# A change to a kernel

A Trainium2 kernel in raw Bass. Each change is traced through the code before it is run; then its result is given, and at the end why.

## The inputs

From the reference program:

~~~python
D_MODEL = 1024
BATCH = 1
SEQ = 512
DEPTH = 1
DEC_BATCH = 8
DEC_SEQ = 1
PAST_LEN = 2048
PAGE_SIZE = 128
HEAD_DIM = 64
GDN_HEADS = 8
FOX_HEADS = 8
GDN_WIDTH = GDN_HEADS * HEAD_DIM
FOX_WIDTH = FOX_HEADS * HEAD_DIM
MIX_WIDTH = GDN_WIDTH + FOX_WIDTH
CONV_WIDTH = 4
GDN_CHUNK = 64
FOX_BLOCK = 128
PROJ_SPLITS = (GDN_WIDTH, GDN_WIDTH, GDN_WIDTH, GDN_WIDTH, GDN_HEADS, GDN_HEADS, FOX_WIDTH, FOX_WIDTH, FOX_WIDTH, FOX_HEADS)
PROJ_WIDTH = 4 * GDN_WIDTH + 2 * GDN_HEADS + 3 * FOX_WIDTH + FOX_HEADS
PEER_HEADS = 8
N_KEYS = 128
N_EXPERTS = N_KEYS * N_KEYS
PEER_TOPK = 16
PEER_DK_HALF = 128
PEER_BLOCK = 256
N_MOD = 6
EPS = 1e-6
kernel_name = 'hymba_gdn_fox_peer_adaln_step'
~~~

The reference program's inputs, by name, type and shape:

~~~text
x_prompt: float32 [1, 512, 1024]
x_sample: float32 [8, 1, 1024]
cache_k: float32 [1, 160, 128, 8, 64]
cache_v: float32 [1, 160, 128, 8, 64]
cache_logf: float32 [1, 160, 128, 8]
state_conv: float32 [1, 8, 3, 1536]
state_delta: float32 [1, 8, 8, 64, 64]
page_table: int32 [8, 16]
c_prompt: float32 [1, 1024]
c_sample: float32 [8, 1024]
w_mod: float32 [1, 1024, 6144]
b_mod: float32 [1, 6144]
w_in: float32 [1, 1024, 3608]
conv_w: float32 [1, 4, 1536]
a_log: float32 [1, 8]
dt_bias: float32 [1, 8]
gdn_norm_w: float32 [1, 64]
fox_fb: float32 [1, 8]
w_out: float32 [1, 1024, 1024]
peer_wq: float32 [1, 1024, 2048]
peer_subkeys: float32 [1, 8, 2, 128, 128]
peer_u: float32 [1, 16384, 1024]
peer_v: float32 [1, 16384, 1024]
final_norm_w: float32 [1024]
~~~

## The kernel

This version passes the check below. Parts that the changes do not touch are left out, as marked.

~~~python
from contextlib import ExitStack
import concourse.bass as bass
from concourse import mybir
F32 = mybir.dt.float32
U32 = mybir.dt.uint32
I32 = mybir.dt.int32
ALU = mybir.AluOpType
ACT = mybir.ActivationFunctionType
AXX = mybir.AxisListType.X
P = 128
D_MODEL, SEQ, NB = 1024, 512, 8
HEADS, HD = 8, 64
WID = HEADS * HD
PAGES = 16
KT = D_MODEL // P
TILES = SEQ // P
TOK = SEQ + NB
CONV = 3 * WID
TAPS = 4
# ... lines 20 to 26 stand in the diff
def hybrid_decoder_step(nc, a, o):
    ctx = ExitStack()
    with ctx:
        sems = {}
        def S(name):
            if name not in sems:
                sems[name] = ctx.enter_context(nc.semaphore(name))
            return sems[name]
        def sb(name, shape, dt=F32):
            return ctx.enter_context(nc.sbuf_tensor(name, shape, dt))
        def dram(name, shape):
            return nc.dram_tensor(name, shape, F32, kind="Internal").ap()
        ident = sb("ident", [P, P])
        ones = sb("ones", [P, P])
        upper = sb("upper", [P, P])
        lower = sb("lower", [P, P])
# ... lines 43 to 45 left out
        small = sb("small", [P, 1024])
        RING = sb("RING", [P, 3, KT * SLOTW])
        HT = sb("HT", [P, KT, TOK])
        MV = sb("MV", [P, 4, D_MODEL])
        RQ64 = sb("RQ64", [P, 328])
        R1 = sb("R1", [P, 14336])
        R2 = sb("R2", [P, 14700])
        banks = [ctx.enter_context(nc.psum_tensor(f"bank{i}", [P, 512], F32)) for i in range(8)]
        def part(_t, _at, _n, /, **dims):
            v = _t[:, _at:_at + _n]
            if not dims:
                return v
            names = list(dims)
            return v.rearrange(f"row ({' '.join(names)}) -> row {' '.join(names)}", **{k: dims[k] for k in names[1:]})
# ... lines 60 to 62 left out
        FQ = part(R1, 10240, 2048, j=4, t=SEQ)
        FK = part(R1, 12288, 2048, j=4, t=SEQ)
        C9 = R2[:, 0:1024]
        SC9 = R2[:, 1024:2048]
        KO = part(R2, 0, 1024, n=2, c=512)
# ... lines 68 to 86 stand in the diff
        SV = part(R2, 12288, 320, n=5, c=HD)
        QGT_, KB_, KBG_, KG_ = (R2[:, i * 512:(i + 1) * 512] for i in range(4))
# ... lines 89 to 91 left out
        BATCH = [[part(R2, 4096 + b * 3584 + i * 512, 512, m=4, c=P) for i in range(7)] for b in range(2)]
# ... lines 93 to 96 left out
        KG4 = [part(R2, 12652, 2048, g=4, c=512), part(R2, 9216, 2048, g=4, c=512),
               MV[:, 0:2, :].rearrange("p n d -> p (n d)").rearrange("p (g c) -> p g c", g=4), part(R1, 12288, 2048, g=4, c=512),
               MV[:, 2:4, :].rearrange("p n d -> p (n d)").rearrange("p (g c) -> p g c", g=4)]
# ... lines 100 to 106 stand in the diff
            nth = sum(1 for i in range(m + 1) if buffer_of(i) == buffer_of(m))
            eng.wait_ge(S(f"kv_in{buffer_of(m)}"), 64 * nth)
# ... lines 109 to 111 left out
        SC = part(SLOT2, 0, 1088, h=HEADS, b=NB, g=17)
# ... lines 113 to 174 left out
        CW = part(small, 72, 48, j=TAPS, b=12)
        BIAS = part(small, 120, 24, n=3, h=8)
        GATE = part(small, 144, 120, t=5, n=24)
        TAILI = part(small, 264, 36, b=12, n=3)
        BETA = part(small, 300, 40, t=5, h=8)
        G = part(small, 340, 40, t=5, h=8)
# ... lines 181 to 188 stand in the diff
        GC = part(small, 658, 32, t=4, h=8)
# ... lines 190 to 200 left out
        LNB = RQ64[:, 0:64]
        M64 = RQ64[:, 64:128]
        SN = RQ64[:, 128:136]
# ... lines 204 to 208 left out
        def SRAW(g):
            return PS[0:NB, g * 512:(g + 1) * 512]
        def SCONV(g):
            return PSC[0:NB, g * 512:(g + 1) * 512]
        def wide(v, n):
            return v.rearrange("p (m o) -> p m o", o=1).to_broadcast([v.shape[0], v.shape[1], n])
        def FOUR(m):
            return m[:, :].rearrange("p (o c) -> p o c", o=1).to_broadcast([P, 4, P])
        def fox_out(j):
# ... lines 218 to 224 stand in the diff
        pick_d = dram("pick_d", [2, NB * PH, TOPK])
        pools = {"A": [0, 1, 2], "V": [3], "D": [4, 5, 6, 7]}
        taken = {"A": 0, "V": 0, "D": 0}
# ... lines 228 to 230 left out
        def take_bank(job, pool):
            n = taken[pool]
            taken[pool] += 1
            size = len(pools[pool])
            b = pools[pool][n % size]
            if n >= size:
                nc.tensor.wait_ge(S(f"bank{b}_free"), n // size)
            job_of[job] = (b, n // size + 1)
            newest[0] = job
            return banks[b]
        def full_bank(eng, job):
            b, use = job_of[job]
            eng.wait_ge(S(f"bank{b}_full"), use)
            return banks[b]
        def job_done(eng, job):
            b, use = job_of[job]
            eng.wait_ge(S(f"bank{b}_full"), use)
        def job_read(eng, job):
            b, use = job_of[job]
            eng.wait_ge(S(f"bank{b}_free"), use)
        def full(job):
            return S(f"bank{job_of[job][0]}_full")
        def free(job):
            return S(f"bank{job_of[job][0]}_free")
# ... lines 255 to 265 left out
        before = [next((m for m in range(n - 1, -1, -1) if slot_of[m] == slot_of[n]), None) for n in range(len(chunks))]
# ... lines 267 to 271 left out
        def ring_ready(eng, name):
            n = chunk_at[name]
# ... lines 274 to 284 stand in the diff
            return [bb for bb in range(NB) if value_turn(4 * bb + 3) + behind == z]
# ... lines 286 to 328 left out
        def _(pe):
            def mm(out, lhsT, rhs, start=True, stop=True, sem=None, **k):
                i = nc.tensor.matmul(out, lhsT, rhs, start=start, stop=stop, **k)
                if sem is not None:
                    i.then_inc(sem, 1)
                return i
# ... lines 335 to 372 left out
            def samples_out(name, w):
# ... lines 374 to 407 left out
            for t in range(TILES):
# ... lines 409 to 424 stand in the diff
                for t in range(TILES):
                    tr(b[:, t * P:(t + 1) * P], CACT[:, cb % 2, t * P:(t + 1) * P], full(("cvT", cb)) if t == 3 else None)
            for g, name in enumerate(("gq", "gk", "gv")):
                w = ring_ready(pe, name)
                for j in range(4):
                    cb = g * 4 + j
                    project(("cv", cb), "A", lambda k: w[:, k, j * P:(j + 1) * P], lambda k: HT[:, k, 0:SEQ])
                    if cb >= 2:
# ... lines 433 to 440 stand in the diff
                for j in range(4):
                    tr(b[0:3, j * P:(j + 1) * P], TAILI[:, q * 4 + j, :], full(("tail", q)) if j == 3 else None)
            def forget_turns():
                pe.wait_ge(S("logf_pages"), 16)
# ... lines 445 to 450 left out
            def head_of(h):
# ... lines 452 to 464 stand in the diff
                job_read(pe, ("sc", u))
                b = take_bank(("pT", u), "D")
# ... lines 467 to 475 left out
            def forget_sums():
                job_read(pe, ("lp", 0))
                job_read(pe, ("lp", 1))
                for half in range(2):
                    rhs = SLOT2[:, 2112 + half * 512:2112 + half * 512 + 512]
                    b = take_bank(("lsum", half), "D")
                    mm(b[:, :], lower[:, :], rhs, sem=full(("lsum", half)))
                    b = take_bank(("ltot", half), "D")
                    mm(b[:, :], ones[:, :], rhs, sem=full(("ltot", half)))
# ... lines 485 to 488 left out
            def sample_max_spread():
                pe.wait_ge(S("sample_softmax"), 2)
                b = take_bank("smB", "D")
                mm(b[:, 0:64], ones[0:64, :], TDG[0:64, :], sem=full("smB"))
# ... lines 493 to 496 left out
            def head_weights(rows, bb, g):
                at = bb * 17 + g
# ... lines 499 to 540 left out
            def products(i, hb):
                heads = range(hb, HEADS, 2)
                b = take_bank(("dec", i, hb), "D")
                for m, h in enumerate(heads):
                    mm(b[:, m * P:(m + 1) * P], G[:, i, h:h + 1].to_broadcast([P, P]), upper[:, :],
                       sem=full(("dec", i, hb)) if m == 3 else None)
# ... lines 547 to 553 left out
            def solve(i, hb, lv):
                _, AT, AQ, X, Y, M0, M1 = BATCH[hb]
                T = BATCH[hb][0]
# ... lines 557 to 565 left out
                    mm(b[:, m * P:(m + 1) * P], M[:, m, :], X[:, m, :] if lv else ident[:, :], sem=full(("T", i, hb, lv)) if m == 3 else None)
            def solve2(i, hb, lv):
                _, AT, AQ, X, Y, M0, M1 = BATCH[hb]
                T = BATCH[hb][0]
# ... lines 570 to 576 left out
            def state(i):
# ... lines 578 to 600 left out
                for j in range(4):
                    mm(b[:, j * P:(j + 1) * P], KG_[:, j * P:(j + 1) * P], VN[:, 2 * j:2 * j + 2, :].rearrange("p h d -> p (h d)"),
                       sem=full(("dS", i)) if j == 3 else None)
# ... lines 604 to 744 left out
        def _(act):
# ... lines 746 to 764 left out
            def sample_rows(job, col, func, scale=1.0):
# ... lines 766 to 770 left out
                act.sem_inc(free(job), 1)
            cols_done = [0]
            for t in range(4):
                b = full_bank(act, ("fv", t))
                A(VT[:, t, :], b[:, :], ACT.Copy).then_inc(free(("fv", t)), 1)
            sample_rows(("fv", 4), COL_FV, ACT.Copy)
            for name, dst, scale, col in (("fq", FQ, HD ** -0.5, COL_FQ), ("fk", FK, 1.0, COL_FK)):
                sample_rows((name, 4), col, ACT.Copy, scale)
                for j in range(4):
                    b = full_bank(act, (name, j))
                    A(dst[:, j, :], b[:, :], ACT.Copy, scale=scale).then_inc(S(name + "_ready"), 1)
                    act.wait_ge(S(name + "_ready"), j + 1)
                    act.sem_inc(free((name, j)), 1)
# ... lines 784 to 788 left out
            for t0, n, tt in ((0, P, 4), (4, NB, 1)):
                v = GW[0:n, t0:t0 + tt, :]
                A(v, v, ACT.Exp, scale=-1.0).then_inc(S("gate_exp"), 1)
# ... lines 792 to 795 left out
            A(BIAS[:, 2, :], BIAS[:, 2, :], ACT.Exp).then_inc(S("gate_ln"), 1)
            def conv_silu(cb):
                act.wait_ge(S("conv_sum"), cb + 1)
# ... lines 799 to 824 stand in the diff
                A(SQ if i else SQ_FIRST, GT[:, i, 0:1024], ACT.Square).then_inc(S("gdn_sq"), 1)
# ... lines 826 to 828 left out
            for u in range(32):
                w = P * (u % 4 + 1)
                b = full_bank(act, ("sc", u))
                act.wait_ge(S("fox_max"), u + 1)
# ... lines 833 to 839 stand in the diff
                    act.wait_ge(S("sample_softmax"), 3)
                    A(SLOT2[:, 0:1088], SLOT2[:, 0:1088], ACT.Exp).then_inc(S("sexp"), 1)
# ... lines 842 to 845 left out
                if u == SRULE_AT[0] + 2:
                    act.wait_ge(S("srule"), 1)
                    A(SSM[0:64, 4:6], SSM[0:64, 2:4], ACT.Sqrt, bias=EPSB[0:64, :]).then_inc(S("srule_act"), 1)
                    A(SSM[0:64, 6:7], SSM[0:64, 1:2], ACT.Exp).then_inc(S("srule_act"), 1)
            act.wait_ge(S("srule"), 5)
            A(SSM[0:64, 4:5], SSM[0:64, 2:3], ACT.Sqrt, scale=1.0 / HD, bias=EPSB[0:64, :]).then_inc(S("srule_act"), 1)
            def out_roots(i):
                act.wait_ge(S("o_ss"), i + 1)
                A(RQO, RQO, ACT.Sqrt, scale=1.0 / HD, bias=EPSB).then_inc(S("o_root"), 1)
            for i in range(TILES):
                for name, dst in (("q", TQ), ("k", TK), ("kb", TKB), ("qG", TQG)):
                    b = full_bank(act, ("t" + name, i))
                    A(dst, b[:, :].rearrange("p (j c) -> p j c", j=4), ACT.Copy).then_inc(free(("t" + name, i)), 1)
                for hb in range(2):
                    act.wait_ge(S("exponents"), 2 * i + hb + 1)
                    A(BATCH[hb][0], BATCH[hb][0], ACT.Exp).then_inc(S("decay_matrix"), 1)
                for lv in range(1, 7):
                    for hb in range(2):
# ... lines 864 to 866 left out
                        A(BATCH[hb][0], b[:, :].rearrange("p (m c) -> p m c", m=4), ACT.Copy).then_inc(free(("T", i, hb, lv)), 1)
# ... lines 868 to 953 left out
            for e in events:
# ... lines 955 to 967 left out
                if (n, s_) == (25, 6):
                    act.wait_ge(S("sample_picks"), 1)
                    A(GT64[0:64], FV64[0:64], ACT.Exp, bias=MX64[0:64], accum_out=SUM64[0:64]).then_inc(S("sample_exp"), 1)
# ... lines 971 to 974 left out
        def _(dve):
            V = nc.vector
            count = [0]
            def step(ins):
                count[0] += 1
                ins.then_inc(S("dve_steps"), 1)
            def settle():
# ... lines 982 to 988 stand in the diff
            step(V.tensor_tensor(upper[:, :], E, C, ALU.is_le))
            step(V.tensor_tensor(lower[:, :], E, C, ALU.is_gt))
# ... lines 991 to 1005 left out
            def mod_row(j, nth):
# ... lines 1007 to 1016 left out
                dve.sem_inc(free(("mod", j)), 1)
            def norm_sum(x, out, ss):
                V.scalar_tensor_tensor(out, x, 1.0, x, ALU.mult, ALU.mult, accum_out=ss[0]).then_inc(S("sumsq"), 1)
            def norm_apply(nth, x, out, sh, sc, ss):
# ... lines 1021 to 1026 left out
                V.tensor_tensor(out, out, sh, ALU.add).then_inc(S("h_ready"), 1)
# ... lines 1028 to 1053 left out
            def key_group(n):
                dve.wait_ge(S("kprod"), n + 1)
                V.tensor_reduce(SC[:, :, n // 4, (n % 4) * 4:(n % 4) * 4 + 4].rearrange("p h g -> p g h"),
# ... lines 1057 to 1063 stand in the diff
            V.tensor_copy(GATE[0:NB, 4, 0:16], b[0:NB, 64:80]).then_inc(free("gab"), 1)
            job_read(dve, "gab")
# ... lines 1066 to 1074 left out
            for t0, n, tt in both:
                for at, frm in ((0, 0), (8, 16)):
                    v = GATE[0:n, t0:t0 + tt, frm:frm + 8]
                    step(V.scalar_tensor_tensor(GW[0:n, t0:t0 + tt, at:at + 8], v, -1.0, v, ALU.mult, ALU.max))
# ... lines 1079 to 1084 stand in the diff
                step(V.scalar_tensor_tensor(G[0:n, t0:t0 + tt, :], GATE[0:n, t0:t0 + tt, 0:8], 0.0,
                                            GW[0:n, t0:t0 + tt, 0:8], ALU.max, ALU.add))
                step(V.scalar_tensor_tensor(LOGF[0:n, t0:t0 + tt, :], GATE[0:n, t0:t0 + tt, 16:24], 0.0,
                                            GW[0:n, t0:t0 + tt, 8:16], ALU.min, ALU.subtract))
            settle()
            for t0, n, tt in both:
                step(V.reciprocal(BETA[0:n, t0:t0 + tt, :], BETA[0:n, t0:t0 + tt, :]))
                step(V.scalar_tensor_tensor(G[0:n, t0:t0 + tt, :], G[0:n, t0:t0 + tt, :], -1.0,
# ... lines 1093 to 1148 stand in the diff
            conv_tokens(11)
            for q in range(3):
                b = full_bank(dve, ("tail", q))
                V.tensor_copy(TAILO[0:3, q * 512:(q + 1) * 512], b[0:3, :]).then_inc(S("tail_out"), 1)
                dve.wait_ge(S("tail_out"), q + 1)
# ... lines 1154 to 1159 stand in the diff
            def fox_max(u):
                w = P * (u % 4 + 1)
                job_done(dve, ("sc", u))
                V.tensor_reduce(NM[:, u:u + 1], banks[job_of[("sc", u)][0]][:, 0:w], AXX, ALU.max, negate=True)\
# ... lines 1164 to 1179 left out
            def srule_norms():
# ... lines 1181 to 1184 left out
                V.tensor_reduce(SSM[SR, 2:4], t, AXX, ALU.add).then_inc(S("srule"), 1)
# ... lines 1186 to 1213 left out
            def srule_gate():
# ... lines 1215 to 1225 left out
            def forget_after():
                for half in range(2):
                    b = full_bank(dve, ("lsum", half))
                    at = slice(2112 + half * 512, 2624 + half * 512)
# ... lines 1230 to 1240 left out
            def sample_scores():
# ... lines 1242 to 1250 left out
            def sample_max():
# ... lines 1252 to 1255 left out
            def sample_shift():
# ... lines 1257 to 1260 left out
            def sample_exp_sums():
                dve.wait_ge(S("sexp"), 1)
                V.tensor_reduce(M64, flat(SC), AXX, ALU.add).then_inc(S("sample_softmax"), 1)
            def sample_probs():
# ... lines 1265 to 1267 left out
                V.tensor_tensor(flat(SC), flat(SC), wide(SRCP, 17), ALU.mult).then_inc(S("sample_softmax"), 1)
# ... lines 1269 to 1278 left out
            def norm_sums(i):
                v8 = token_heads(i)[2]
                dve.wait_ge(S("gdn_sq"), i + 1)
                V.tensor_reduce(RQ, (SQ if i else SQ_FIRST).rearrange("p (n d) -> p n d", d=HD), AXX, ALU.add).then_inc(S("gdn_ss"), 1)
                step(V.tensor_tensor(v8, v8, wide(BETA[:, i, :], HD), ALU.mult))
            def norm_scale(i):
                q8, k8, _ = token_heads(i)
                dve.wait_ge(S("gdn_root"), i + 1)
                step(V.reciprocal(RQ, RQ))
                settle()
                step(V.tensor_scalar(RQ[:, 0:8], RQ[:, 0:8], HD ** -0.5, None, ALU.mult))
                step(V.tensor_tensor(k8, k8, wide(RQ[:, 8:16], HD), ALU.mult))
                settle()
                step(V.tensor_tensor(q8, q8, wide(RQ[:, 0:8], HD), ALU.mult))
                settle()
# ... lines 1294 to 1300 stand in the diff
                for bb in sample_at(z, 1):
# ... lines 1302 to 1322 left out
            dve.sem_inc(S("state"), 1)
            def out_sums(i):
# ... lines 1325 to 1331 left out
                V.tensor_reduce(RQO, t8, AXX, ALU.add).then_inc(S("o_ss"), 1)
                step(V.tensor_tensor(O8, O8, three(GZ[:, i, :]), ALU.mult))
            def out_scale(i):
# ... lines 1335 to 1337 left out
                settle()
# ... lines 1339 to 1345 stand in the diff
                step(V.tensor_tensor(three(KBG_), k8, wide(NBG[:, i, :], HD), ALU.mult))
# ... lines 1347 to 1351 left out
                for hb in range(2):
                    D, AT, AQ, X, Y, M0, M1 = BATCH[hb]
                    b = full_bank(dve, ("dec", i, hb))
                    V.tensor_tensor(D, b[:, :].rearrange("p (m c) -> p m c", m=4), wide(GC[:, i, hb:8:2], P),
                                    ALU.subtract).then_inc(free(("dec", i, hb)), 1)
                    job_read(dve, ("dec", i, hb))
                    V.tensor_tensor(D, D, FOUR(hide_e), ALU.min).then_inc(S("exponents"), 1)
# ... lines 1359 to 1365 left out
                    dve.sem_inc(S("decay_used"), 1)
                for lv in range(7):
                    sample_heads_at(FOX_STEPS + 7 * i + lv)
                    sample_values_at(FOX_STEPS + 7 * i + lv)
                    for hb in range(2):
                        D, AT, AQ, X, Y, M0, M1 = BATCH[hb]
                        if lv == 0:
                            b = full_bank(dve, ("T", i, hb, 0))
                            V.tensor_tensor(X, FOUR(ident), b[:, :].rearrange("p (m c) -> p m c", m=4), ALU.subtract)\
                                .then_inc(free(("T", i, hb, 0)), 1)
# ... lines 1376 to 1448 left out
            def picks(n, src, fv, eix):
# ... lines 1450 to 1452 left out
                for rnd in range(2):
                    at = slice(rnd * 8, rnd * 8 + 8)
# ... lines 1455 to 1472 left out
                for rnd in range(2):
                    at = slice(rnd * 8, rnd * 8 + 8)
# ... lines 1475 to 1637 left out
        def _(pool):
            nc.gpsimd.iota(ints[:, 0, :], [[0, P]], base=0, channel_multiplier=1).then_inc(S("iota"), 1)
            nc.gpsimd.iota(ints[:, 1, :], [[1, P]], base=0, channel_multiplier=0).then_inc(S("iota"), 1)
            T = nc.gpsimd.tensor_tensor
            n = [0]
            def step(ins):
                n[0] += 1
                ins.then_inc(S("pool_steps"), 1)
                pool.wait_ge(S("pool_steps"), n[0])
            pool.wait_ge(S("tables_in"), 80)
            job_done(pool, last_job[2])
            nc.gpsimd.indirect_dma_start(LG, None, a["cache_logf"][0].rearrange("n p h -> n (p h)"),
                                         bass.IndirectOffsetOnAxis(ap=PTI, axis=0)).then_inc(S("logf_pages"), 16)
            def key_product(n):
                pages_ready(pool, n)
# ... lines 1653 to 1672 stand in the diff
            for u in range(34):
                if u == SRULE_AT[1]:
                    pool.wait_ge(S("srule"), 2)
                    T(SSP[SR], SS0[SR], over_v(SV[SR, 1, :]), ALU.mult).then_inc(S("srule_pool"), 1)
                if u == SRULE_AT[2]:
                    pool.wait_ge(S("srule"), 3)
                    T(SSP[SR], over_v(SV[SR, 1, :]), over_k(SV[SR, 2, :]), ALU.mult).then_inc(S("srule_pool"), 1)
                if u == SRULE_AT[3]:
                    pool.wait_ge(S("srule"), 4)
                    T(SSP[SR], SS0[SR], over_v(SV[SR, 0, :]), ALU.mult).then_inc(S("srule_pool"), 1)
            def mask(i, lv):
                for hb in range(2):
                    AT, M = BATCH[hb][1], BATCH[hb][5 + lv % 2]
# ... lines 1686 to 1693 left out
                    T(M, AT, level[:, lv:lv + 1, :].to_broadcast([P, 4, P]), ALU.mult).then_inc(S(f"level{hb}"), 1)
# ... lines 1695 to 1720 left out
        def _(sp):
            def load(dst, src, sem, **k):
                sp.dma_start(dst, src, **k).then_inc(S(sem), 16)
            stored = {}
            def store(dst, src, sem):
                sp.dma_start(dst, src, allow_slow_non_contiguous=src.shape[-1] == 1).then_inc(S(sem), 16)
                stored[sem] = stored.get(sem, 0) + 16
# ... lines 1728 to 1730 left out
            def chunk(n):
                name, src = chunks[n]
                if before[n] is not None:
                    job_done(sp, last_job[before[n]])
                load(slot(name), src, f"ring{slot_of[n]}_loaded")
            def bmod(j):
                if j >= 2:
                    sp.wait_ge(S("mod_row"), 4 * (j - 1))
                for g in range(4):
                    at = j * 512 + g * P
                    load(BMR(j)[32 * g:32 * g + 9], a["b_mod"][:, at:at + P].to_broadcast([9, P]), f"bmod{j % 2}")
            def mod_store(j):
                sp.wait_ge(S("mod_row"), 4 * (j + 1))
                for g in range(4):
                    at = j * 512 + g * P
# ... lines 1746 to 1771 left out
            for i, at in enumerate((0, D_MODEL)):
                load(MV[:, i, :], mod_d[0:1, at:at + D_MODEL].to_broadcast([P, D_MODEL]), "mv_prompt")
            for i, at in enumerate((0, D_MODEL)):
# ... lines 1775 to 1785 stand in the diff
                for g in range(4):
                    load(pages(m)[:, g, :], a[cache][0, bass.ds(numbers[g], 1)].rearrange("o p h d -> p (o h d)"), f"kv_in{buffer_of(m)}")
            def key_pages(n):
                numbers = page_numbers(n)
                b, q = divmod(n, 4)
                if q == 0:
                    if b >= 2:
                        sp.wait_ge(S("kprod"), 4 * (b - 1))
                    load(QB[:, b % 2, :], samp_d[b:b + 1, 4, :].to_broadcast([P, 512]), f"qb_in{b % 2}")
                if group_before(n) is not None:
                    sp.wait_ge(S("kred"), group_before(n) + 1)
                cache_group("cache_k", n, numbers)
            def sconv_load(g):
                if g:
                    sp.wait_ge(S("sconv_done"), g)
                load(SST[0:NB, :, :], a["state_conv"][0, :, :, g * 512:(g + 1) * 512], "sconv_in")
                load(SCW[0:NB, :, :], a["conv_w"][:, :, g * 512:(g + 1) * 512].to_broadcast([NB, 4, 512]), "sconv_in")
# ... lines 1803 to 1809 left out
            sp.wait_ge(S("samp_out"), 16)
# ... lines 1811 to 1819 left out
            store(o["v_sample"][0, :, 0].rearrange("b h d -> b (h d)"), PS[0:NB, COL_FV:COL_FV + 512], "samples_out")
            for n in range(6, 11):
                key_pages(n)
# ... lines 1823 to 1881 stand in the diff
            load(SSM[0:64, 0:1], sgate_d[0].rearrange("b (h o) -> b h o", o=1), "srule_in", allow_slow_non_contiguous=True)
            load(SSM[0:64, 1:2], sgate_d[1].rearrange("b (h o) -> b h o", o=1), "srule_in", allow_slow_non_contiguous=True)
# ... lines 1884 to 1889 left out
            def value_pages(n):
# ... lines 1891 to 1895 left out
                if before_ is not None and before_ >= 32:
                    sp.wait_ge(S("values_read"), before_ - 32 + 1)
                cache_group("cache_v", 32 + n, numbers)
                if q == 0:
                    if b >= 2:
# ... lines 1901 to 1914 stand in the diff
                    load(OGS, samp_d[:, 5, :], "ogs_in")
# ... lines 1916 to 2027 left out
~~~

## The check

Each version is built for the chip and then run in the instruction-level simulator with its race detector on. The run must end, and the outputs must be finite and agree with the reference within bounds. A version can fail by a data race, a semaphore race, a deadlock, NaN or inf, wrong values, a read of memory that it has not written, or a refusal by the build. The simulator fills memory that was never written with NaN and refuses most reads of bytes that still belong to an earlier tile.

## Change 1, to the kernel above

~~~diff
--- before.py
+++ after.py
@@ -20,7 +20,7 @@
 NEXP, NKEY, TOPK, PH = 16384, 128, 16, 8
 NEG = -1.0e30
 EPS = 1e-6
-SRULE_AT = (10, 14, 18, 24, 29)
+SRULE_AT = (16, 18, 22, 26, 30)
 COL_Q, COL_K, COL_V, COL_Z, COL_AB, COL_FQ, COL_FK, COL_FV = 0, 512, 1024, 1536, 2048, 2064, 2576, 3088
 PROJ = 3608
 SLOTW = 528
@@ -68,19 +68,17 @@
         XR = part(R2, 2048, 2048, n=2, c=1024)
         HJ = part(R2, 4096, 2048, n=2, c=1024)
         PS = R2[:, 2048:2048 + PROJ]
-        RAW = part(R2, 6144, 1032, n=2, c=516)
-        CACC = part(R2, 7176, 1024, n=2, c=512)
-        CACT = part(R2, 8200, 1024, n=2, c=512)
+        CACC = part(R2, 6144, 1024, n=2, c=512)
+        CACT = part(R2, 7168, 1024, n=2, c=512)
         ints = R2[:, 7176:7688].bitcast(I32).rearrange("p (n c) -> p n c", n=4)
         SCW = part(R2, 0, 2048, n=4, c=512)
-        SST = part(R2, 6144, 1536, n=3, c=512)
-        STMP = R2[:, 7680:8192]
+        SST = part(R2, 10760, 1536, n=3, c=512)
         PSC = R2[:, 9224:9224 + CONV]
-        TAILO = R2[:, 10760:10760 + CONV]
+        TAILO = R2[:, 6656:6656 + CONV]
         HFLAT = HT[:, :, :].rearrange("p k t -> p (k t)")
         PT = part(HFLAT, 1024, 1024, n=2, c=512)
-        FA = part(HFLAT, 2048, 1024, n=2, c=512)
-        FB = part(HFLAT, 3072, 1024, n=2, c=512)
+        FQO = part(HFLAT, 2048, 2048, j=4, t=SEQ)
+        FORGET = [MV[:, 2, 256:384], HFLAT[:, 256:512], MV[:, 2, 384:768], HFLAT[:, 512:1024]]
         SS0 = part(R2, 0, 4096, k=HD, v=HD)
         SSP = part(R2, 4096, 4096, k=HD, v=HD)
         PR = part(R2, 8192, 1024, n=2, c=512)
@@ -100,7 +98,7 @@
         def buffer_of(m):
             if m < 32:
                 return (2, 4, 0)[m % 3]
-            return (0, 1 if m < 48 else 3, 2)[m % 3]
+            return (0, 1 if m < 40 else 3, 2)[m % 3]
         def pages(m):
             return KG4[buffer_of(m)]
         def pages_ready(eng, m):
@@ -181,8 +179,6 @@
         LOGF = part(small, 380, 40, t=5, h=8)
         GW = part(small, 420, 120, t=5, n=24)
         SS = small[:, 540:560]
-        FR = R2[:, 1024:1536]
-        NFR = R2[:, 1536:2048]
         RS = small[:, 562:594]
         NM = small[:, 594:626]
         RI = small[:, 626:658]
@@ -218,7 +214,6 @@
             return (EX if j == 0 else FQ[:, j - 1, :]).rearrange("p (t c) -> p t c", t=TILES)
         samp_d = dram("samp_d", [NB, 6, 512])
         sgate_d = dram("sgate_d", [3, NB, 8])
-        frow_d = dram("frow_d", [2, 8, SEQ])
         h2s_d = dram("h2s_d", [NB, D_MODEL])
         mod_d = dram("mod_d", [9, 6 * D_MODEL])
         scs_d = dram("scs_d", [NB, 2048])
@@ -274,11 +269,11 @@
             eng.wait_ge(S(f"ring{slot_of[n]}_loaded"), 16 * (slot_of[:n].count(slot_of[n]) + 1))
             return slot(name)
         FOX_STEPS = 34
-        KEYS_BEFORE = 12
+        KEYS_BEFORE = 19
         def keys_at(cb):
             return range(KEYS_BEFORE + cb * (32 - KEYS_BEFORE) // 12, KEYS_BEFORE + (cb + 1) * (32 - KEYS_BEFORE) // 12)
         def value_turn(n):
-            return 18 + n if n < 16 else FOX_STEPS + (n - 16) // 2
+            return 18 + 2 * n if n < 8 else FOX_STEPS + n - 8
         def values_at(z):
             return [n for n in range(32) if value_turn(n) == z]
         def sample_at(z, behind):
@@ -409,16 +404,19 @@
                 b = take_bank(("ktok", t), "D")
                 for j in range(4):
                     tr(b[:, j * P:(j + 1) * P], FK[:, j, t * P:(t + 1) * P], full(("ktok", t)) if j == 3 else None)
-            pe.wait_ge(S("gates_ready"), 1)
-            b = take_bank("frow", "D")
-            for i in range(TILES):
-                for j in range(i + 1):
-                    mm(b[0:8, i * P:(i + 1) * P], LOGF[:, j, :], upper[:, :] if j == i else ones[:, :], j == 0, j == i,
-                       full("frow") if i == j == TILES - 1 else None)
-            b = take_bank("gsum", "D")
-            g32 = small[:, 340:372]
-            mm(b[:, 0:32], upper[:, :], g32)
-            mm(b[:, 32:64], ones[:, :], g32, sem=full("gsum"))
+            def decay_sums():
+                pe.wait_ge(S("gates_ready"), 1)
+                b = take_bank("gsum", "D")
+                g32 = small[:, 340:372]
+                mm(b[:, 0:32], upper[:, :], g32)
+                mm(b[:, 32:64], ones[:, :], g32, sem=full("gsum"))
+            def forget_rows(i):
+                b = take_bank(("frow", i), "D")
+                for t in range(i + 1):
+                    at = b[0:8, t * P:(t + 1) * P]
+                    mm(at, LOGF[:, t, :], upper[:, :] if t == i else lower[:, :], True, t >= i - 1, full(("frow", i)) if t == i else None)
+                    for x in range(t + 1, i):
+                        mm(at, LOGF[:, x, :], ones[:, :], False, x == i - 1)
             def conv_back(cb):
                 pe.wait_ge(S("conv_act"), cb + 1)
                 b = take_bank(("cvT", cb), "D")
@@ -433,8 +431,12 @@
                         conv_back(cb - 2)
                 samples_out(name, w)
                 last_job.append(newest[0])
+                if g == 0:
+                    decay_sums()
             conv_back(10)
             conv_back(11)
+            for i in range(TILES):
+                forget_rows(i)
             pe.wait_ge(S("tails"), 12)
             for q in range(3):
                 b = take_bank(("tail", q), "D")
@@ -452,13 +454,14 @@
                 return slice((h % 2) * HD, (h % 2) * HD + HD), h // 2
             def fox_scores(u):
                 h, i = divmod(u, 4)
-                r, j = head_of(h)
-                if i == 0:
-                    pe.wait_ge(S(f"frow_in{h % 2}"), 32 * (h // 2 + 1))
+                if h == 0:
+                    job_read(pe, ("frow", i))
+                if u == 0:
+                    pe.wait_ge(S("fox_zero"), 5)
                 b = take_bank(("sc", u), "A")
                 w = P * (i + 1)
-                mm(b[:, 0:w], FQ[r, j, i * P:(i + 1) * P], FK[r, j, 0:w], True, False)
-                mm(b[:, 0:w], FA[0:2, h % 2, i * P:(i + 1) * P], FB[0:2, h % 2, 0:w], False, False)
+                mm(b[:, 0:w], (FQO if h % 2 else FQ)[:, h // 2, i * P:(i + 1) * P], FK[:, h // 2, 0:w], True, False)
+                mm(b[:, 0:w], ident[:, h:h + 1].to_broadcast([P, P]), FORGET[i][:, 0:w], False, False)
                 mm(b[:, i * P:w], ident[:, :], hide_q[:, :], False, True, full(("sc", u)))
             def fox_turn(u):
                 i = u % 4
@@ -799,26 +802,32 @@
                 if cb >= 2:
                     job_done(act, ("cvT", cb - 2))
                 A(CACT[:, cb % 2, :], CACC[:, cb % 2, :], ACT.Silu).then_inc(S("conv_act"), 1)
-            act.wait_ge(S("gsums"), 1)
-            A(small[:, 690:722], small[:, 658:690], ACT.Exp).then_inc(S("decays"), 1)
-            A(small[:, 754:786], small[:, 754:786], ACT.Exp).then_inc(S("decays"), 1)
-            A(small[:, 722:754], small[:, 722:754], ACT.Exp).then_inc(S("decays"), 1)
-            act.wait_ge(S("raw_zero"), 1)
             for g, name in enumerate(("gq", "gk", "gv")):
                 for j in range(4):
                     cb = g * 4 + j
                     b = full_bank(act, ("cv", cb))
                     if cb >= 2:
-                        act.wait_ge(S("tails"), cb - 1)
-                    A(RAW[:, cb % 2, 3:515], b[:, :], ACT.Copy).then_inc(S("raw_ready"), 1)
-                    act.wait_ge(S("raw_ready"), cb + 1)
-                    act.sem_inc(free(("cv", cb)), 1)
+                        act.wait_ge(S("conv_act"), cb - 1)
+                    A(CACC[:, cb % 2, :], b[:, :], ACT.Copy, scale=CW[:, 3, cb:cb + 1]).then_inc(S("conv_last_tap"), 1)
+                    A(TAILI[:, cb, :], b[:, 509:512], ACT.Copy).then_inc(S("tails"), 1)
                     if cb >= 1:
                         conv_silu(cb - 1)
                 sample_rows((name, 4), g * 512, ACT.Copy)
                 act.sem_inc(S("sample_raw"), 1)
+                if g == 1:
+                    act.wait_ge(S("gsums"), 1)
+                    A(small[:, 690:722], small[:, 658:690], ACT.Exp).then_inc(S("decays"), 1)
+                    A(small[:, 754:786], small[:, 754:786], ACT.Exp).then_inc(S("decays"), 1)
+                    A(small[:, 722:754], small[:, 722:754], ACT.Exp).then_inc(S("decays"), 1)
             conv_silu(11)
             act.sem_inc(S("sample_ready"), 1)
+            act.wait_ge(S("fox_zero"), 2)
+            for i in range(TILES):
+                b = full_bank(act, ("frow", i))
+                if i:
+                    A(FORGET[i][0:8, 0:i * P], b[0:8, 0:i * P], ACT.Copy).then_inc(S("forget_cols"), 1)
+                    act.wait_ge(S("forget_cols"), i)
+                A(FORGET[i][0:8, i * P:(i + 1) * P], b[0:8, i * P:(i + 1) * P], ACT.Copy, scale=-1.0).then_inc(free(("frow", i)), 1)
             job_done(act, ("cvT", 11))
             def squares(i):
                 act.wait_ge(S("sq_free"), i + 1)
@@ -833,7 +842,7 @@
                 if u >= 2:
                     job_done(act, ("pT", u - 2))
                 A(PR[:, u % 2, 0:w], b[:, 0:w], ACT.Exp, bias=NM[:, u:u + 1], accum_out=RS[:, u:u + 1]).then_inc(free(("sc", u)), 1)
-                if u == 6:
+                if u == 10:
                     act.wait_ge(S("sconv_done"), 3)
                     A(PSC[0:NB, :], PSC[0:NB, :], ACT.Silu).then_inc(S("sconv_silu"), 1)
                 if u == 14:
@@ -982,7 +991,6 @@
                 dve.wait_ge(S("dve_steps"), count[0])
             step(V.memset(ones[:, :], 1.0))
             step(V.memset(EPSB[:, :], EPS))
-            V.memset(RAW[:, :, 0:3], 0.0).then_inc(S("raw_zero"), 1)
             dve.wait_ge(S("iota"), 2)
             E, C = ints[:, 0, :], ints[:, 1, :]
             V.tensor_tensor(ident[:, :], E, C, ALU.is_equal).then_inc(S("ident_ready"), 1)
@@ -1057,7 +1065,7 @@
                                 pages(n).rearrange("p g (h d) -> p g h d", d=HD), AXX, ALU.add).then_inc(S("kred"), 1)
             job_done(dve, last_job[2])
             V.memset(SC[:, :, :, 16], NEG).then_inc(S("scores_cleared"), 1)
-            for n in range(KEYS_BEFORE):
+            for n in range(KEYS_BEFORE - 1):
                 key_group(n)
             b = full_bank(dve, "gab")
             step(V.tensor_copy(GATE[:, 0:4, 0:16], b[:, 0:64].rearrange("p (t h) -> p t h", h=16)))
@@ -1079,6 +1087,15 @@
                 step(V.tensor_copy(GW[0:n, t0:t0 + tt, 16:24], GATE[0:n, t0:t0 + tt, 8:16]))
             settle()
             dve.sem_inc(S("gate_abs"), 1)
+            for t in range(TILES):
+                b = full_bank(dve, ("ktok", t))
+                if t >= 2:
+                    dve.wait_ge(S(f"k_out{t % 2}"), 16 * (t // 2))
+                V.tensor_copy(KO[:, t % 2, :], b[:, :]).then_inc(S("ktok_copied"), 1)
+                dve.wait_ge(S("ktok_copied"), t + 1)
+                dve.sem_inc(free(("ktok", t)), 1)
+                if t == 1:
+                    key_group(KEYS_BEFORE - 1)
             dve.wait_ge(S("gate_ln"), 3)
             for t0, n, tt in both:
                 step(V.tensor_scalar_add(BETA[0:n, t0:t0 + tt, :], GW[0:n, t0:t0 + tt, 16:24], 1.0))
@@ -1093,56 +1110,40 @@
                                             BIAS[0:n, 2:3, :].to_broadcast([n, tt, 8]), ALU.mult, ALU.mult))
             settle()
             dve.sem_inc(S("gates_ready"), 1)
-            for t in range(TILES):
-                b = full_bank(dve, ("ktok", t))
-                if t >= 2:
-                    dve.wait_ge(S(f"k_out{t % 2}"), 16 * (t // 2))
-                V.tensor_copy(KO[:, t % 2, :], b[:, :]).then_inc(S("ktok_copied"), 1)
-                dve.wait_ge(S("ktok_copied"), t + 1)
-                dve.sem_inc(free(("ktok", t)), 1)
-            b = full_bank(dve, "frow")
-            step(V.tensor_copy(FR[0:8, :], b[0:8, :]))
-            V.tensor_scalar(NFR[0:8, :], b[0:8, :], -1.0, None, ALU.mult).then_inc(free("frow"), 1)
-            b = full_bank(dve, "gsum")
-            step(V.tensor_copy(small[:, 658:690], b[:, 0:32]))
-            V.tensor_copy(small[:, 722:754], b[:, 32:64]).then_inc(free("gsum"), 1)
-            job_read(dve, "gsum")
-            job_read(dve, "frow")
-            settle()
-            dve.sem_inc(S("frows"), 1)
-            step(V.tensor_tensor(small[:, 754:786], small[:, 722:754], small[:, 658:690], ALU.subtract))
-            settle()
-            dve.sem_inc(S("gsums"), 1)
-            dve.wait_ge(S("decays"), 3)
-            step(V.scalar_tensor_tensor(small[:, 786:818], small[:, 300:332], -1.0, small[:, 690:722], ALU.mult, ALU.mult))
+            def decays_in():
+                b = full_bank(dve, "gsum")
+                step(V.tensor_copy(small[:, 658:690], b[:, 0:32]))
+                V.tensor_copy(small[:, 722:754], b[:, 32:64]).then_inc(free("gsum"), 1)
+                job_read(dve, "gsum")
+                settle()
+                step(V.tensor_tensor(small[:, 754:786], small[:, 722:754], small[:, 658:690], ALU.subtract))
+                settle()
+                dve.sem_inc(S("gsums"), 1)
             flat = lambda v: v.rearrange("p h b g -> p (h b) g")
             three = lambda v: v.rearrange("p (h d) -> p h d", h=8)
             TP = LG.rearrange("p (h b g) -> p h b g", h=HEADS, b=NB)
             def conv_block(cb):
-                dve.wait_ge(S("raw_ready"), cb + 1)
-                r, acc = RAW[:, cb % 2, :], CACC[:, cb % 2, :]
-                if cb >= 2:
-                    dve.wait_ge(S("conv_act"), cb - 1)
-                V.tensor_copy(TAILI[:, cb, :], r[:, 512:515]).then_inc(S("tails_early"), 1)
-                step(V.tensor_scalar(acc, r[:, 0:512], CW[:, 0, cb:cb + 1], None, ALU.mult))
-                for j in range(1, 3):
+                b = full_bank(dve, ("cv", cb))
+                acc = CACC[:, cb % 2, :]
+                dve.wait_ge(S("conv_last_tap"), cb + 1)
+                dve.wait_ge(S("tails"), cb + 1)
+                for j in (2, 1):
+                    step(V.scalar_tensor_tensor(acc[:, 3 - j:512], b[:, 0:509 + j], CW[:, j, cb:cb + 1], acc[:, 3 - j:512], ALU.mult, ALU.add))
                     settle()
-                    step(V.scalar_tensor_tensor(acc, r[:, j:j + 512], CW[:, j, cb:cb + 1], acc, ALU.mult, ALU.add))
-                settle()
-                V.scalar_tensor_tensor(acc, r[:, 3:515], CW[:, 3, cb:cb + 1], acc, ALU.mult, ALU.add)\
+                V.scalar_tensor_tensor(acc[:, 3:512], b[:, 0:509], CW[:, 0, cb:cb + 1], acc[:, 3:512], ALU.mult, ALU.add)\
                     .then_inc(S("conv_sum"), 1)
                 dve.wait_ge(S("conv_sum"), cb + 1)
-                dve.wait_ge(S("tails_early"), cb + 1)
-                dve.sem_inc(S("tails"), 1)
+                dve.sem_inc(free(("cv", cb)), 1)
             def conv_tokens(cb):
                 b = full_bank(dve, ("cvT", cb))
                 V.tensor_copy(GT[:, :, cb * P:(cb + 1) * P], b[:, :].rearrange("p (t c) -> p t c", t=TILES))\
                     .then_inc(free(("cvT", cb)), 1)
-            dve.wait_ge(S("raw_zero"), 1)
             for cb in range(12):
                 conv_block(cb)
                 if cb >= 2:
                     conv_tokens(cb - 2)
+                if cb == 4:
+                    decays_in()
                 for n in keys_at(cb):
                     key_group(n)
             conv_tokens(10)
@@ -1154,6 +1155,8 @@
                 dve.sem_inc(free(("tail", q)), 1)
             dve.wait_ge(S("sample_ready"), 1)
             T8 = CACC[0:NB, 0, :]
+            dve.wait_ge(S("decays"), 3)
+            step(V.scalar_tensor_tensor(small[:, 786:818], small[:, 300:332], -1.0, small[:, 690:722], ALU.mult, ALU.mult))
             step(V.tensor_tensor(T8, PS[0:NB, COL_FQ:COL_FQ + 512], PS[0:NB, COL_FK:COL_FK + 512], ALU.mult))
             settle()
             V.tensor_reduce(SN[0:NB, :], T8.rearrange("p (h d) -> p h d", h=8), AXX, ALU.add).then_inc(S("new_score"), 1)
@@ -1294,7 +1297,7 @@
             def first_squares():
                 dve.wait_ge(S("psbuf_free"), 1)
                 dve.sem_inc(S("sq_free"), 1)
-            between = {1: forget_after, 9: sample_scores, 11: sample_max, 13: sample_shift, 15: sample_exp_sums, 17: sample_probs, 26: first_squares, 30: lambda: norm_sums(0), 31: srule_gate, 33: lambda: norm_scale(0)}
+            between = {1: forget_after, 9: sample_scores, 11: sample_max, 13: sample_shift, 15: sample_exp_sums, 17: sample_probs, 26: first_squares, 30: lambda: norm_sums(0), 32: srule_gate, 33: lambda: norm_scale(0)}
             between.update(zip(SRULE_AT, (srule_norms, srule_scale, srule_new, srule_state, srule_out)))
             forget_turned()
             def sample_heads_at(z):
@@ -1339,7 +1342,7 @@
                 step(V.tensor_tensor(O8, O8, wide(RQO, HD), ALU.mult))
                 settle()
                 dve.sem_inc(S("gdn_out"), 1)
-            dve.wait_ge(S("values_read"), 16)
+            dve.wait_ge(S("values_read"), 8)
             for i in range(TILES):
                 q8, k8, v8 = token_heads(i)
                 step(V.tensor_tensor(three(KB_), k8, wide(BETA[:, i, :], HD), ALU.mult))
@@ -1653,20 +1656,27 @@
                 pool.wait_ge(S(f"qb_in{n // 4 % 2}"), 16 * (n // 8 + 1))
                 k = pages(n)
                 T(k, k, QB[:, n // 4 % 2:n // 4 % 2 + 1, :].to_broadcast([P, 4, 512]), ALU.mult).then_inc(S("kprod"), 1)
+            def sample_conv(g):
+                pool.wait_ge(S("sconv_in"), 32 * (g + 1))
+                pool.wait_ge(S("sample_raw"), g + 1)
+                step(T(SCONV(g), SRAW(g), SCW[0:NB, 3, :], ALU.mult))
+                for j in range(3):
+                    step(T(SST[0:NB, j, :], SST[0:NB, j, :], SCW[0:NB, j, :], ALU.mult))
+                    step(T(SCONV(g), SCONV(g), SST[0:NB, j, :], ALU.add))
+                pool.sem_inc(S("sconv_done"), 1)
             for n_ in range(32):
                 key_product(n_)
+            for g in range(2):
+                sample_conv(g)
             job_done(pool, ("gv", 4))
-            nc.gpsimd.memset(FA[0:2, :, :], 1.0).then_inc(S("frow_ones"), 1)
-            nc.gpsimd.memset(FB[0:2, :, :], 1.0).then_inc(S("frow_ones"), 1)
-            for g in range(3):
-                pool.wait_ge(S("sconv_in"), 32 * (g + 1))
-                pool.wait_ge(S("sample_raw"), g + 1)
-                x = SRAW(g)
-                step(T(SCONV(g), x, SCW[0:NB, 3, :], ALU.mult))
-                for j in range(3):
-                    step(T(STMP[0:NB, :], SST[0:NB, j, :], SCW[0:NB, j, :], ALU.mult))
-                    step(T(SCONV(g), SCONV(g), STMP[0:NB, :], ALU.add))
-                pool.sem_inc(S("sconv_done"), 1)
+            pool.wait_ge(S("kred"), 32)
+            nc.gpsimd.memset(MV[:, 2, 256:768], 0.0).then_inc(S("fox_zero"), 1)
+            nc.gpsimd.memset(HFLAT[:, 256:1024], 0.0).then_inc(S("fox_zero"), 1)
+            nc.gpsimd.tensor_copy(FQO[64:P, :, :], FQ[64:P, :, :]).then_inc(S("fox_zero"), 1)
+            nc.gpsimd.memset(FQO[0:64, :, :], 0.0).then_inc(S("fox_zero"), 1)
+            pool.wait_ge(S("fox_zero"), 4)
+            nc.gpsimd.memset(FQ[64:P, :, :], 0.0).then_inc(S("fox_zero"), 1)
+            sample_conv(2)
             SR = slice(0, 64)
             over_v = lambda v: wide(v, HD)
             over_k = lambda v: v.rearrange("p (o d) -> p o d", o=1).to_broadcast([64, HD, HD])
@@ -1775,11 +1785,6 @@
                 load(MV[0:NB, 2 + i, :], mod_d[1:9, at:at + D_MODEL], "mv_sample")
             for t in range(2, 5):
                 x_load(t)
-            def frow_load(h):
-                if h >= 2:
-                    job_done(sp, ("sc", 4 * (h - 2) + 3))
-                load(FA[1:2, h % 2, :], frow_d[0, h:h + 1, :], f"frow_in{h % 2}")
-                load(FB[0:1, h % 2, :], frow_d[1, h:h + 1, :], f"frow_in{h % 2}")
             def page_numbers(n):
                 return [sp.value_load(PTB[0:1, 4 * n + g:4 * n + g + 1], min_val=0, max_val=a["cache_k"].shape[1] - 1) for g in range(4)]
             def cache_group(cache, m, numbers):
@@ -1823,59 +1828,51 @@
             chunk(8)
             job_read(sp, ("fk", 4))
             store(o["k_sample"][0, :, 0].rearrange("b h d -> b (h d)"), PS[0:NB, COL_FK:COL_FK + 512], "samples_out")
-            for n in range(11, KEYS_BEFORE + 3):
+            for n in range(11, KEYS_BEFORE):
                 key_pages(n)
-            chunk(9)
             for t in range(TILES):
                 sp.wait_ge(S("ktok_copied"), t + 1)
                 store(o["k_prompt"][0, 0, t * P:(t + 1) * P].rearrange("t h d -> t (h d)"), KO[:, t % 2, :], f"k_out{t % 2}")
+            chunk(9)
+            for n in range(KEYS_BEFORE, 25):
+                key_pages(n)
+            chunk(10)
             sp.wait_ge(S("gates_ready"), 1)
             store(o["logf_prompt"][0, 0].rearrange("(t p) h -> p t h", p=P), LOGF[:, 0:4, :], "results_out")
-            store(o["logf_sample"][0, :, 0], LOGF[0:NB, 4, :], "results_out")
-            sp.wait_ge(S("frows"), 1)
-            store(frow_d[0], FR[0:8, :], "frow_out")
-            store(frow_d[1], NFR[0:8, :], "frow_out")
-            for cb in range(12):
-                if cb == 4:
-                    chunk(10)
-                if cb == 8:
-                    chunk(11)
-                for n in keys_at(cb):
-                    if n + 3 < 32:
-                        key_pages(n + 3)
-            chunk(12)
-            sp.wait_ge(S("frow_out"), 32)
-            sp.wait_ge(S("frow_ones"), 2)
-            frow_load(0)
-            frow_load(1)
-            sp.wait_ge(S("sample_raw"), 3)
+            store(o["logf_sample"][0, :, 0], LOGF[0:NB, 4, :], "samples_out")
+            for n in range(25, 32):
+                key_pages(n)
             sp.wait_ge(S("k_out0"), 32)
             sp.wait_ge(S("k_out1"), 32)
-            job_done(sp, ("cvT", 11))
+            sconv_load(0)
+            chunk(11)
+            sconv_load(1)
+            chunk(12)
+            sconv_load(2)
             sp.wait_ge(S("kred"), 32)
-            sp.wait_ge(S("new_score"), 1)
             bmod(4)
             bmod(5)
-            for g in range(3):
-                sconv_load(g)
-            frow_load(2)
+            sp.wait_ge(S("sample_raw"), 3)
             store(o["conv_sample"][0, :, 0:2], a["state_conv"][0, :, 1:3], "samples_out")
             store(o["conv_sample"][0, :, 2], PS[0:NB, 0:CONV], "samples_out")
             sp.wait_ge(S("tail_out"), 3)
             store(o["conv_prompt"][0, 0], TAILO[0:3, :], "samples_out")
+            sp.wait_ge(S("new_score"), 1)
+            store(sgate_d[2], SN[0:NB, :], "samp_out")
+            for sem in ("samp_out", "samples_out"):
+                sp.wait_ge(S(sem), stored[sem])
+            load(LNB, o["logf_sample"][0, :, 0].rearrange("(o b) h -> o (b h)", o=1).to_broadcast([P, 64]), "new_in")
+            load(SC[0:1, :, :, 16], sgate_d[2:3].rearrange("o b h -> o h b"), "new_in", allow_slow_non_contiguous=True)
             sp.wait_ge(S("sconv_silu"), 1)
             for n in range(3):
                 store(samp_d[:, n, :], PSC[0:NB, n * 512:(n + 1) * 512], "samp_out")
             store(samp_d[:, 3, :], PS[0:NB, COL_Z:COL_Z + 512], "samp_out")
             store(sgate_d[0], BETA[0:NB, 4, :], "samp_out")
             store(sgate_d[1], G[0:NB, 4, :], "samp_out")
-            store(sgate_d[2], SN[0:NB, :], "samp_out")
-            for sem in ("samp_out", "frow_out", "samples_out"):
+            for sem in ("samp_out", "samples_out"):
                 sp.wait_ge(S(sem), stored[sem])
             sp.sem_inc(S("psbuf_free"), 1)
             by_head = "b (h d) -> b h d"
-            load(LNB, o["logf_sample"][0, :, 0].rearrange("(o b) h -> o (b h)", o=1).to_broadcast([P, 64]), "new_in")
-            load(SC[0:1, :, :, 16], sgate_d[2:3].rearrange("o b h -> o h b"), "new_in", allow_slow_non_contiguous=True)
             load(SS0[0:64].rearrange("p k v -> p (k v)"), a["state_delta"][0].rearrange("b h k v -> (b h) (k v)"), "srule_in")
             for n in range(4):
                 load(SV[0:64, n, :], samp_d[:, n, :].rearrange(by_head, h=8), "srule_in")
@@ -1901,14 +1898,12 @@
                         job_done(sp, ("pv", b - 2))
                     load(VNEW[:, (b % 2) * 512:(b % 2) * 512 + 512], o["v_sample"][0, b:b + 1, 0].rearrange("b h d -> b (h d)"), f"vnew_in{b % 2}")
             for z in range(FOX_STEPS + 28):
-                if z % 4 == 0 and 8 <= z < 28:
-                    frow_load(z // 4 + 1)
                 if z in (8, 16, 24, 32):
                     next_mod(z // 8 + 3)
-                if z == 26:
+                if z == 30:
                     sp.wait_ge(S("srule"), 4)
                     store(o["delta_sample"][0].rearrange("b h k v -> (b h) (k v)"), SS0[0:64].rearrange("p k v -> p (k v)"), "srule_stored")
-                if z == 32:
+                if z == 34:
                     sp.wait_ge(S("srule"), 6)
                     store(samp_d[:, 5, :].rearrange(by_head, h=8), SV[0:64, 4, :], "srule_stored")
                     sp.wait_ge(S("srule_stored"), 32)
~~~

### Trace

1. Hunks in order.
- `SRULE_AT` becomes `(16, 18, 22, 26, 30)`.
- RAW and STMP go. CACC moves to R2 6144–7168, CACT to 7168–8192, SST to 10760–12296 and TAILO to 6656–8192. FQO takes HFLAT 2048–4096. FORGET takes MV[:,2,256:768] and HFLAT 256–1024.
- `buffer_of` switches buffer 1 to 3 at m=40. FR, NFR and `frow_d` go.
- `KEYS_BEFORE` becomes 19, and `value_turn` is slower.
- PE: `decay_sums` moves after gq, `forget_rows(i)` is new, and scores use full-height FQ/FQO plus a FORGET matmul.
- ACT: the last tap goes straight from PSUM, TAILI is written here, the FORGET copies are new, and PSC Silu moves to u=10.
- DVE: ktok copies come earlier, `decays_in` runs at cb 4, conv taps read PSUM, and the GDN loop waits `values_read` 8.
- Pool: `sample_conv` works in place, with five `fox_zero` operations.
- SP: a new order, `logf_sample` under `samples_out`, and `new_in` loads earlier.

2. Convolution arithmetic. ACT writes `CACC = b * CW[3]`. DVE adds `acc[:, 3-j:512] += b[:, 0:509+j]*CW[j]`: j=2 is 511 wide, j=1 is 510, j=0 is 509. That is x[t-3+j], with zero padding implicit. Each step reads one PSUM operand, which the Trainium skill's PSUM page permits for VectorE. `scale=CW[:, 3, cb:cb+1]` is a [P,1] scale, which its ScalarE page allows. TAILI takes columns 509–511, the same values that RAW 512–514 held.

3. Could ACT and DVE touch the cv bank together? ACT reads it twice, with `conv_last_tap` and `tails`; DVE waits both at cb+1 before its first read. The bank is freed only after `conv_sum` reaches cb+1. ACT rewrites CACC[cb%2] after `conv_act` ≥ cb-1, so Silu of cb-2 has completed. No collision remains.

4. TAILO over CACC[1] and CACT. The tail copies follow `conv_tokens(11)`, whose cvT 11 needs `conv_act` 12, so every Silu is done. cvT 10 and 11 have finished reading CACT by then. T8 at 6144–6656 is clear of TAILO. SSP covers TAILO later, but SP waits all of `samples_out` before `psbuf_free` and the `srule_in` loads.

5. `forget_rows`. For i=3: t=0 runs lower, then ones for x=1 and x=2 with stop at x=2; t=1 adds x=2; t=2 is lower with stop True; t=3 is upper with stop and the semaphore. `upper` is E≤C (inclusive), `lower` is E>C. So earlier blocks give the sum after key s up to block i, and block i gives the inclusive sum, negated by ACT. That is F_start−F_s. The query's own term is missing; it is constant along a row, and the maximum comes from the same scores, so softmax is unchanged. Each group closes before the next start, so clearing the bank's written bits harms nothing.

6. Full-height scores. Odd heads use FQO with rows 0–63 zero, even heads FQ with rows 64–127 zero. Is FQ copied before being zeroed? Pool waits `fox_zero` 4 after the FQO copy and memset. FQ itself was complete: pool A's bank reuse makes PE wait the frees ACT gives after `fq_ready`, and Pool waits `("gv", 4)` from later PE work. PE waits `fox_zero` 5 at u=0. The selector `ident[:, h:h+1].to_broadcast([P, P])` picks row h; FORGET rows 8–127 are zeroed. Widths 128, 256, 384 and 512 match w. FQ[:, j-1] is overwritten by `fox_out(j)` only after its heads are finished, and FQO is separate.

7. Who else holds FORGET's bytes? Key buffer 4 is MV[:,2:4]; its last group is m=31, and Pool waits `kred` 32 before the memset. HFLAT is HT, and `("gv", 4)` is the last projection in PE order. ACT waits `fox_zero` 2, the two FORGET memsets, since each Q7 core is strict FIFO by the skill's tensor page. PE waits the `frow` free before h=0, and the first ACT copy is waited through `forget_cols`. BMR's columns stand in left-out lines.

8. Key order. `keys_at` gives one group per cb and two at cb 11 (30, 31). `key_pages(18)` waits `kred` 16; DVE does 0–17 first, then group 18 after ktok 1. SP's ktok stores follow page 18, so ktok 2's `k_out0` wait closes. `key_pages(24)` waits `kred` 22, reached at cb 2. `key_pages(31)` waits 29, reached at cb 9. `chunk(10)` precedes page 25, so the gv weights are not behind the waits of pages 25 to 31. No cycle in these.

9. PE waits `gates_ready` after gq, while DVE gives it before `conv_block(0)`. `decays_in` follows cb 4; PE reaches cv 4 after issuing gsum. ACT waits `gsums` only after cb 7. On pool D, cvT 6 reuses gsum's bank, freed at cb 4. Tail 0 needs frow 0 freed by ACT, which needs Pool, which needs `kred` 32 from cb 11 and SP's sconv loads; SP is past page 31 by then. It closes.

10. Sample convolution. SCW covers KO; SP waits both `k_out` at 32. `sconv_load(1)` waits `sconv_done` 1, so in-place SST is read before reload, and two groups never share the `sconv_in` count. SV overlaps SST's last 8 columns, but is loaded after `sconv_silu`, hence after group 2.

11. `SRULE_AT` spacing: does DVE block at step 18 in `srule_scale` on ACT's u=18 root? ACT needs `fox_max` 19 first, and the DVE loop body is left out. In the kernel before, `srule_gate` at step 31 came while ACT's third root followed its whole loop, including `fox_max` 32. If the gate waits that root, `fox_max(z)` precedes `between[z]`, and zero margin is tolerable at 18. The gate's wait is unseen, so this is a residual risk. The gate at 32 has more slack; SP's waits on `srule` 4 at z=30 and 6 at z=34 match.

12. Values. m=34 and 37 use buffer 1 (R2 9216–11264), which BATCH[1] overlaps; `values_read` 8 covers n=0–7. m=40 now first enters buffer 3, which is FK. Its turn is 34, as m=49's was at turn 34 before. The guard against still-running scores is in left-out lines; a guard keyed on the buffer would cover it, a literal n would not. The last turn is 57, inside 62 steps.

13. `new_in`. SP waits `new_score`, stores SN under `samp_out` and waits both totals before the loads, so `logf_sample` has landed. Nothing in that chain needs a fox step. PSC Silu at u=10 needs `sconv_done` 3, which does not depend on fox either.

14. No printed line shows a fault. The riskiest new access is the FORGET and FQ zeroing over live bytes, closed by `kred` 32, `("gv", 4)` and `fox_zero` 4 and 5. The remaining doubts are the unseen FK guard and the step-18 margin. The forecast is a pass.

Verdict before the run: it passes the check (chance of passing: 77 in 100).

### Result

The version failed with a data race.

~~~text
RaceCondition: Serialization hazard (Pool instruction with Q7 core 4 reading SBUF partitions 64-79 then Pool instruction with Q7 core 0 reading SBUF partitions 64-79): the earlier instruction completes at semaphore $127 >= 16 and engine Pool has only waited for $127 >= 0 when the current instruction issues; two Q7 cores both reading, or both writing, the same 16 SBUF partitions at the same time can corrupt data and hang the Pool engine (seen on trn2 hardware). Make the Pool engine wait for the earlier instruction's completion before it issues the current one.
Earlier instruction:
I-14174 :  PL DMACopy out=[dt.float32@RING_set+9536:[[12672, 128], [1, 1024]]] in=[dt.float32@in_cache_logf_set:[[1024, 160], [1, 1024]], dt.uint32@small_set+834:[[1024, 128], [1, 1]], R[Pool_last_index_14172]] queue=qPoolDynamic mode=Copy oob_is_err=True cce_op=AluOpType.bypass single_packet=False ant_dge_precooked=False  update:S[logf_pages]+=16
Current instruction:
I-14309 :  PL TensorCopy out=[dt.float32@HT_set+268288:[[4160, 64], [1, 2048]]] in=[dt.float32@R1_set+927744:[[14336, 64], [1, 2048]]]  update:S[fox_zero]++1
~~~

## Trying a fix

Both instructions are Pool's. The earlier is the indirect DMA that gathers `cache_logf`; it reads its 128-row offset table `PTI`, so core 4 reads partitions 64-79, and `$127` is `logf_pages`, at 16 when done. The later, raising `fox_zero`, is the new `tensor_copy(FQO[64:P], FQ[64:P])`. Cores are counted from its start partition 64, so core 0 reads 64-79. No printed Pool line waits for `logf_pages`; queue order gives no completion. That copy set it off.

The same slip is once more nearby: the two 128-row memsets write 64-79 with core 4 before the copy writes there with core 0. Pool must wait for completion at each change of partition base: 16 and `fox_zero` 2 before the copy, 5 after the last memset.

~~~diff
--- before.py
+++ after.py
@@ -1673,8 +1673,11 @@
             nc.gpsimd.memset(MV[:, 2, 256:768], 0.0).then_inc(S("fox_zero"), 1)
             nc.gpsimd.memset(HFLAT[:, 256:1024], 0.0).then_inc(S("fox_zero"), 1)
+            pool.wait_ge(S("logf_pages"), 16)
+            pool.wait_ge(S("fox_zero"), 2)
             nc.gpsimd.tensor_copy(FQO[64:P, :, :], FQ[64:P, :, :]).then_inc(S("fox_zero"), 1)
             nc.gpsimd.memset(FQO[0:64, :, :], 0.0).then_inc(S("fox_zero"), 1)
             pool.wait_ge(S("fox_zero"), 4)
             nc.gpsimd.memset(FQ[64:P, :, :], 0.0).then_inc(S("fox_zero"), 1)
+            pool.wait_ge(S("fox_zero"), 5)
             sample_conv(2)
             SR = slice(0, 64)
~~~

Each shift between base 0 and base 64 now follows the completion of the work before it. The key products are already covered through `kred` 32. All new waits are for earlier Pool work, so they close no cycle. What remains is a fault this early stop hid: the unseen `BMR` columns beside `FORGET`, the value guard on FK, or a detector that ignores indirect waits. Chance of passing: 69 in 100.

The patched version deadlocked.

~~~text
DeadlockException: Deadlock detected!
simulate(): machine quiescent with 10 timeline(s) still parked — deadlock:
  Core 0: PE waits for ACT, ACT waits for DVE, DVE waits for PE.
  Core 0: PE is stuck at I-1521 (EventSemaphore, just before kernel.py:332): bank1_free (Sem116) is 25 and must be >= 26. ACT I-6724 (Activation, kernel.py:844) would add 1, but comes 2 instructions after I-6720, where ACT is stuck; 31 more instructions would add to it.
  Core 0: ACT is stuck at I-6720 (Activation, kernel.py:834): sq_free (Sem184) is 0 and must be >= 1. DVE I-10270 (EventSemaphore, just before kernel.py:1388) would add 1, but comes 66 instructions after I-10149, where DVE is stuck; 2 more instructions would add to it.
[cut]
~~~

### A second try, on top of the first

The first fault is gone; another that it hid now shows. ACT stands at line 834, the Square in `squares`, with `sq_free` 0. Only `first_squares` gives the first count, yet the increment named lies near line 1388, past the fox loop: `first_squares` is no longer in the program.

`between` holds it under 26 and `norm_sums(0)` under 30. Then `between.update(zip(SRULE_AT, ...))` writes `srule_state` under 26 and `srule_out` under 30, replacing both. The old 24 and 29 collided with nothing; the new `SRULE_AT` set this off. The remaining lines of the message are the knock-on: ACT frees no bank 1, so PE and then DVE stop.

Both calls must return at their old steps, beside the new ones. Moving either could disturb ACT's unseen order.

~~~diff
--- before.py
+++ after.py
@@ -1299,5 +1299,5 @@
                 dve.sem_inc(S("sq_free"), 1)
             between = {1: forget_after, 9: sample_scores, 11: sample_max, 13: sample_shift, 15: sample_exp_sums, 17: sample_probs, 26: first_squares, 30: lambda: norm_sums(0), 32: srule_gate, 33: lambda: norm_scale(0)}
-            between.update(zip(SRULE_AT, (srule_norms, srule_scale, srule_new, srule_state, srule_out)))
+            between.update(zip(SRULE_AT, (srule_norms, srule_scale, srule_new, lambda: (first_squares(), srule_state()), lambda: (srule_out(), norm_sums(0)))))
             forget_turned()
             def sample_heads_at(z):
~~~

Step 26 gives `sq_free` before the state work can block, and step 30 keeps the old order, `srule_out` before `norm_sums(0)`. So ACT's Square and the wait in `norm_scale(0)` both find their producers, and the other `SRULE_AT` keys meet no entry. Neither added call needs a later step. The risk is what the deadlock hid: the guard on FK for page group 40, the later srule stores against the delta loop, and wrong values. Chance of passing: 73 in 100.

The patched version passed the check.

The run confirms the two repairs together; the patched version was not run on a chip. It cures both faults and gives up no part of the change. The wait for `fox_zero` 5 was not tested alone, and the waits of `step` in `sample_conv(2)` already stand between that memset and `mask`'s `T`, so it is not shown that this one is needed.

"Each shift between base 0 and base 64 now follows the completion" is false: `memset(FQO[0:64])` follows the copy unwaited, on other partitions. For the same reason "at each change of partition base" is too strict: against this hazard the wait is needed only where another core reads the partitions that the instruction reads, or writes those that it writes. "Both calls must return at their old steps" is stronger than the run shows: both calls must be in the schedule at steps that their waiters allow, and no other steps were tried.

## Why change 1 failed

The Trainium skill's GPSIMD page adds that consecutive Pool instructions are no barrier between cores. Before the change the Pool instructions printed for this stretch started at partition 0, so each core kept to its own partitions and the open gather did no harm.

The second rule is Python's: `dict.update` replaces the value under an existing key and reports nothing. A schedule built from two sources then loses a function while the program still builds, and its waiters are left without a producer. The old `SRULE_AT` steps 10, 14, 18, 24 and 29 met no key of `between`. This loss does not depend on timing, so a chip would wait as well.

The trace in hindsight. Step 6 looked at the failing copy and asked only about its data, whether `FQ` was complete and was copied before being zeroed. It never asked which Q7 core serves partitions 64-127, nor which earlier Pool instruction was still open. The first printed Pool operand with a start other than 0 showed the place.

Step 7's "each Q7 core is strict FIFO" is not the error. An instruction completes only when all eight cores are done, so ACT's wait on `fox_zero` 2 does cover the two memsets. Per-core FIFO does not order different cores, though, so it cannot order the copy against the gather.

Step 11 weighed the spacing of `SRULE_AT` and the waits around it, but did not compare its five numbers with the keys of `between`, printed one line above the `update`. Two of them, 26 and 30, are in both.

Step 9 miscounts one bank. Pool D has four banks and the jobs after `gsum` are cvT 2, 3, 4 and 5, so cvT 5, not cvT 6, reuses its bank. The free at cb 4 still comes in time.

Step 14 says that no printed line shows a fault; printed lines show both. The step named `fox_zero` 4 and 5 among the waits that close the riskiest access; these come after the failing copy, and `kred` 32 and `("gv", 4)` do not wait for the gather.

To carry over. When a Pool compute instruction is added whose operand starts at a partition other than 0, map its cores from that start and check that Pool has waited the completion of every earlier Pool instruction, indirect gathers included, in which another core reads the partitions that it reads, or writes those that it writes. Check the Pool instructions after it in the same way, since one that starts at partition 0 again changes the cores back. When step numbers that key a schedule are moved, compare them with every key already in it, since `update` replaces silently.
